# A change to a kernel

A Trainium2 kernel in Tile for eight cores. Each change is traced through the code before it is run; then its result is given, and at the end why.

## The inputs

From the reference program:

~~~python
D_MODEL = 1024
BATCH = 1
SEQ = 512
DEPTH = 1
N_META = 16
BLOCK_Q = 128
EPS = 1e-6
ROPE_THETA = 10000.0
ATT_HEADS = 8
Q_LORA = 256
KV_LORA = 128
QK_NOPE = 64
QK_ROPE = 32
V_HEAD = 64
D_ATT = ATT_HEADS * V_HEAD
D_CONV = D_MODEL - D_ATT
CONV_WIDTH = 3
D_MIX = D_ATT + D_CONV
IN_COLS = Q_LORA + KV_LORA + QK_ROPE + 3 * D_CONV
PEER_HEADS = 8
N_KEYS = 128
N_EXPERTS = N_KEYS * N_KEYS
D_KEY = 256
PEER_TOPK = 16
PEER_BLOCK = 64
kernel_name = 'hymba_mla_shortconv_peer_layer'
_drawn_inputs = setup_float32
def setup_float32(seed: int = 0) -> dict:
    key = jax.random.key(0)
    ks = jax.random.split(key, 24)
    f32 = jnp.float32
    def nrm(k, shape, scale):
        return jax.random.normal(k, shape, f32) * scale
    def gain(k, shape):
        return 1.0 + 0.02 * jax.random.normal(k, shape, f32)
    return {
        'x': nrm(ks[0], (BATCH, SEQ, D_MODEL), 1.0),
        'meta_tokens': nrm(ks[1], (N_META, D_MODEL), 1.0),
        'norm1_g': gain(ks[2], (DEPTH, D_MODEL)),
        'w_in': nrm(ks[3], (DEPTH, D_MODEL, IN_COLS), D_MODEL ** -0.5),
        'q_norm_g': gain(ks[4], (DEPTH, Q_LORA)),
        'w_uq': nrm(ks[5], (DEPTH, Q_LORA, ATT_HEADS * (QK_NOPE + QK_ROPE)), Q_LORA ** -0.5),
        'kv_norm_g': gain(ks[6], (DEPTH, KV_LORA)),
        'w_ukv': nrm(ks[7], (DEPTH, KV_LORA, ATT_HEADS * (QK_NOPE + V_HEAD)), KV_LORA ** -0.5),
        'conv_w': nrm(ks[8], (DEPTH, CONV_WIDTH, D_CONV), CONV_WIDTH ** -0.5),
        'conv_b': nrm(ks[9], (DEPTH, D_CONV), 0.01),
        'attn_out_g': gain(ks[10], (DEPTH, D_ATT)),
        'conv_out_g': gain(ks[11], (DEPTH, D_CONV)),
        'w_out': nrm(ks[12], (DEPTH, D_MIX, D_MODEL), D_MIX ** -0.5),
        'norm2_g': gain(ks[13], (DEPTH, D_MODEL)),
        'peer_w_query': nrm(ks[14], (DEPTH, D_MODEL, PEER_HEADS * D_KEY), D_MODEL ** -0.5),
        'peer_keys1': nrm(ks[15], (DEPTH, N_KEYS, D_KEY // 2), (D_KEY // 2) ** -0.5),
        'peer_keys2': nrm(ks[16], (DEPTH, N_KEYS, D_KEY // 2), (D_KEY // 2) ** -0.5),
        'peer_u': nrm(ks[17], (DEPTH, N_EXPERTS, D_MODEL), D_MODEL ** -0.5),
        'peer_v': nrm(ks[18], (DEPTH, N_EXPERTS, D_MODEL), PEER_HEADS ** -0.5),
        'final_g': gain(ks[19], (D_MODEL,)),
    }
def setup_float32(seed=0):
    import zlib
    import numpy as np
    out = dict(_drawn_inputs(seed))
    spreads = {}
    factors = {'q_norm_g': 3.458,
     'conv_b': 4.998,
     'attn_out_g': 9.913,
     'conv_out_g': 10.423,
     'norm2_g': 9.596,
     'final_g': 8.05}
    for name, (base, spread) in spreads.items():
        noise = np.random.default_rng([zlib.crc32(name.encode()), seed]).standard_normal(out[name].shape)
        drawn = base * np.exp(spread * noise) if base else spread * noise
        out[name] = __import__('jax').numpy.asarray(drawn.astype(out[name].dtype))
    for name, factor in factors.items():
        out[name] = (out[name] * factor).astype(out[name].dtype)
    return out
def setup_inputs():
    return {k: jnp.asarray(v).astype(jnp.bfloat16) for k, v in setup_float32(0).items()}
~~~

## The kernel

This version passes the check below. Parts that the changes do not touch are left out, as marked.

~~~python
from contextlib import ExitStack
import numpy as np
import ml_dtypes
from concourse import mybir
import concourse.bass as bass
BF = mybir.dt.bfloat16
F32 = mybir.dt.float32
U32 = mybir.dt.uint32
A = mybir.AluOpType
AF = mybir.ActivationFunctionType
AX = mybir.AxisListType
# ... lines 12 to 18 stand in the diff
        "meta_tokens": (ALL, None),
        "w_uq": (None, None, ALL),
        "w_ukv": (None, None, ALL),
        "peer_w_query": (None, None, ALL),
        "peer_u": (None, ALL, None),
        "peer_v": (None, ALL, None),
    }
def _tables():
    inv = 1.0 / (10000.0 ** (np.arange(0, 32, 2, dtype=np.float32) / np.float32(32)))
    inv = inv.astype(np.float32)
# ... lines 29 to 38 stand in the diff
        p = np.concatenate([16 + 64 * r + np.arange(64), 2 * r + np.arange(2)]).astype(np.float32)
# ... lines 40 to 70 stand in the diff
    with ExitStack() as st:
        sb = st.enter_context(tc.sbuf_pool(name="sb", bufs=1))
        ps = st.enter_context(tc.psum_pool(name="ps", bufs=1))
        early = tc.sbuf_pool(name="ea", bufs=1)
        ea = early.__enter__()
# ... lines 76 to 114 stand in the diff
        wo = ea.tile([128, 8, 1024], BF, name="wo")
        wq = sb.tile([128, 8, 256], BF, name="wq")
        uT = [sb.tile([128, 8, 128], BF, name="uT%d" % i) for i in range(16)]
        vv = sb.tile([128, 16, 1024], BF, name="vv")
        keys0 = sb.tile([128, 2, 128], BF, name="keys0")
        keysT = sb.tile([128, 2, 128], BF, name="keysT")
        fg = sb.tile([16, 1024], BF, name="fg")
        un = [None] * 16
        gate = [None]
        def load(out, in_):
            i_ = nc.sync.dma_start(out=out, in_=in_)
            if gate[0] is not None:
                after(i_, gate[0])
# ... lines 128 to 135 stand in the diff
        v_.memset(onesf[:], 1.0)
        o256 = sb.tile([128, 128], BF, name="o256")
        v_.memset(o256[:], 1.0 / 256)
        o128 = sb.tile([128, 128], BF, name="o128")
        v_.memset(o128[:], 1.0 / 128)
        ones = sb.tile([128, 128], BF, name="ones")
        v_.memset(ones[:], 1.0)
        o1024 = sb.tile([128, 128], BF, name="o1024")
        v_.memset(o1024[:], 1.0 / 1024)
        lat = ea.tile([128, 4, 66], BF, name="lat")
        v_.memset(lat[:], 0.0)
        Vt = ea.tile([128, 4, 128], BF, name="Vt")
        Vm = ea.tile([16, 128], BF, name="Vm")
        v_.memset(Vt[:], 1.0)
        v_.memset(Vm[:], 1.0)
        identf = ea.tile([66, 66], F32, name="identf")
        v_.tensor_copy(out=identf[:], in_=ident[0:66, 0:66])
        wkh = ea.tile([128, 128], BF, name="wkh")
        g_.memset(wkh[:], 0.0)
# ... lines 155 to 166 stand in the diff
            s_.activation(out, out, AF.Exp, scale=-0.5)
        junk = ea.tile([66, 1024], BF, name="junk")
        msq = ea.tile([66, 1], F32, name="msq")
        s_.activation(junk[:], xt[:], AF.Square, scale=1.0 / 32, accum_out=msq[:])
        r1 = ea.tile([66, 1], F32, name="r1")
        rsqrt_(r1[:], msq[:])
        g1p = pt("S01", [128, 8], BF)
        t_.transpose(g1p[:], g1r[:], ident[0:8, 0:8])
        g1 = ea.tile([128, 8], F32, name="g1")
        v_.tensor_copy(out=g1[:], in_=g1p[:])
        xps = pm([128, 8, 66], BF)
        for k in range(8):
            t_.transpose(xps[:, k, :], xt[:, k * 128:(k + 1) * 128], ident[0:66, 0:66])
        xTg = ea.tile([128, 8, 66], BF, name="xTg")
        v_.tensor_tensor(out=xTg[:], in0=xps[:], in1=g1[:].unsqueeze(2).broadcast_to([128, 8, 66]), op=A.mult)
        xTr = ea.tile([128, 8, 66], BF, name="xTr")
        s_.activation(xTr[:], xps[:], AF.Copy)
        dg = ea.tile([66, 66], F32, name="dg")
        v_.tensor_scalar(out=dg[:], in0=identf[:], scalar1=r1[:], scalar2=None, op0=A.mult)
        rps = pt("S2", [128, 66])
# ... lines 187 to 199 stand in the diff
                t_.matmul(lps[:, m, :], win[:, k, m * 128:(m + 1) * 128], xTg[:, k, :], start=(k == 0 and m == 0), stop=(k == 7 and m == 3))
        cc_ = ea.tile([128, 4, 66], F32, name="cc_")
        v_.tensor_tensor(out=cc_[:], in0=lps[:], in1=rbc[:].unsqueeze(1).broadcast_to([128, 4, 66]), op=A.mult)
        sq = ea.tile([128, 3, 66], BF, name="sq")
        s_.activation(sq[:], cc_[:, 0:3, :], AF.Square)
        sps = pt("S01", [128, 2, 66])
        t_.matmul(sps[:, 0, :], o256[:], sq[:, 0, :], start=True, stop=False)
        t_.matmul(sps[:, 0, :], o256[:], sq[:, 1, :], start=False, stop=True)
        t_.matmul(sps[:, 1, :], o128[:], sq[:, 2, :], start=True, stop=True)
        rs = ea.tile([128, 2, 66], F32, name="rs")
        rsqrt_(rs[:], sps[:])
        vps = pt("S2", [128, 23], BF)
        t_.transpose(vps[:], vecr[:], ident[0:23, 0:23])
        vec = sb.tile([128, 23], F32, name="vec")
        v_.tensor_copy(out=vec[:], in_=vps[:])
        kt1 = ea.tile([64, 66], F32, name="kt1")
        kt2 = ea.tile([64, 66], F32, name="kt2")
        v_.tensor_tensor(out=kt1[:], in0=cc_[0:64, 3, :], in1=tk[0:64, :], op=A.mult)
        v_.tensor_tensor(out=kt2[:], in0=cc_[64:128, 3, :], in1=tk[64:128, :], op=A.mult)
        v_.tensor_tensor(out=lat[0:64, 3, :], in0=kt1[:], in1=kt2[:], op=A.add)
# ... lines 220 to 232 stand in the diff
                     ins["w_out"][0, 512 * hf:512 * hf + 512, :].rearrange("(r p) c -> p r c", p=64)[:, 2 * q4:2 * q4 + 2, :])
        load(keys0[:, 0, :], ins["peer_keys1"][0])
        load(keys0[:, 1, :], ins["peer_keys2"][0])
        load(wq[:], ins["peer_w_query"][0].rearrange("(k p) c -> p k c", p=128))
        for i in range(N_PRE):
# ... lines 238 to 271 stand in the diff
            t_.matmul(vps1[64 * (r % 2):64 * (r % 2) + 64, r // 2, :], latA[:, r, 2, 0:64], wukv0[:, 64:128], start=True, stop=True)
        vps2 = pm([16, 64])
        t_.matmul(vps2[:], ckm[:], wukv0[:, 64:128], start=True, stop=True)
        s_.activation(Vt[:, :, 0:64], vps1[:], AF.Copy)
# ... lines 276 to 303 stand in the diff
            z_ = lz[:, qt * 128:(qt + 1) * 128]
            s_.activation(z_, po[64:128, :], AF.Ln)
# ... lines 306 to 328 stand in the diff
        v_.tensor_scalar(out=cva, in0=z[:, 2:514], scalar1=cw(2), scalar2=cw(3), op0=A.mult, op1=A.add)
        v_.scalar_tensor_tensor(out=cva, in0=z[:, 1:513], scalar=cw(1), in1=cva, op0=A.mult, op1=A.add)
        v_.scalar_tensor_tensor(out=cva, in0=z[:, 0:512], scalar=cw(0), in1=cva, op0=A.mult, op1=A.add)
# ... lines 332 to 337 stand in the diff
        v_.tensor_tensor(out=atg[:], in0=rcv[:], in1=vec[:, 7:15].unsqueeze(2).broadcast_to([128, 8, 64]), op=A.mult)
        mps = pm([128, 64])
        for k in range(8):
            t_.matmul(mps[:], blk, sqm[:, k, :], start=(k == 0), stop=(k == 7))
        rsm = ea.tile([128, 64], F32, name="rsm")
        rsqrt_(rsm[:], mps[:])
        mix = ea.tile([128, 8, 64], BF, name="mix")
        v_.tensor_tensor(out=mix[:], in0=atg[:], in1=rsm[:].unsqueeze(1).broadcast_to([128, 8, 64]), op=A.mult)
        wps = pm([128, 8, 64])
        for m in range(8):
            for k in range(8):
                t_.matmul(wps[:, m, :], wo[:, k, m * 128:(m + 1) * 128], mix[:, k, :], start=(k == 0), stop=(k == 7))
        h2 = ea.tile([128, 8, 64], F32, name="h2")
        v_.tensor_tensor(out=h2[:], in0=wps[:], in1=xTr[:, :, 0:64], op=A.add)
        sq2 = ea.tile([128, 8, 64], BF, name="sq2")
        s_.activation(sq2[:], h2[:], AF.Square)
        hg = ea.tile([128, 8, 64], F32, name="hg")
        v_.tensor_tensor(out=hg[:], in0=h2[:], in1=vec[:, 15:23].unsqueeze(2).broadcast_to([128, 8, 64]), op=A.mult)
        nps = pt("S2", [128, 64])
        for k in range(8):
# ... lines 358 to 375 stand in the diff
            load(vv[:, i, :], ins["peer_v"][0, i * 128:(i + 1) * 128, :])
        load(fg[:], ins["final_g"][:].unsqueeze(0).broadcast_to([16, 1024]))
        early.__exit__(None, None, None)
        wk = st.enter_context(tc.sbuf_pool(name="wk", bufs=2, reuse_waits="tile"))
        actg = [wk.tile([128, 4, 512], BF, name="act%d" % g, bufs=1) for g in range(4)]
# ... lines 381 to 392 stand in the diff
                    s_.activation(qo, qi, AF.Copy)
        def scores(c):
            sp = pm([128, 256])
            for h in range(2):
                t_.matmul(sp[:, h * 128:(h + 1) * 128], qT2[:, h, c, :], keysT[:, h, :], start=True, stop=True)
            sc = wk.tile([128, 2, 128], F32, name="sc%d" % c, bufs=1)
            s_.activation(sc[:].rearrange("p a b -> p (a b)"), sp[:], AF.Copy)
            return sc
        def topk(c, sc):
            v16 = wk.tile([128, 2, 16], F32, name="v16")
            i16 = wk.tile([128, 2, 16], U32, name="i16")
            rep = wk.tile([128, 2, 128], F32, name="rep")
            for h in range(2):
                v_.max(out=v16[:, h, 0:8], in_=sc[:, h, :])
                v_.max_index(out=i16[:, h, 0:8], in_max=v16[:, h, 0:8], in_values=sc[:, h, :])
                v_.match_replace(out=rep[:, h, :], in_to_replace=v16[:, h, 0:8], in_values=sc[:, h, :], imm_value=-3e38)
                v_.max(out=v16[:, h, 8:16], in_=rep[:, h, :])
                v_.max_index(out=i16[:, h, 8:16], in_max=v16[:, h, 8:16], in_values=rep[:, h, :])
            cand = wk.tile([128, 16, 16], F32, name="cand")
            v_.tensor_tensor(out=cand[:], in0=v16[:, 0, :].unsqueeze(2).broadcast_to([128, 16, 16]),
                             in1=v16[:, 1, :].unsqueeze(1).broadcast_to([128, 16, 16]), op=A.add)
            candf = cand[:].rearrange("p a b -> p (a b)")
            best = wk.tile([128, 16], F32, name="best")
            fl = wk.tile([128, 16], U32, name="fl")
            rep2 = wk.tile([128, 256], F32, name="rep2")
# ... lines 418 to 422 left out
            nb = wk.tile([128, 1], F32, name="nb")
            zz = wk.tile([128, 1], F32, name="zz")
            th = wk.tile([128, 16], F32, name="th")
            th1 = wk.tile([128, 16], F32, name="th1")
            ex = wk.tile([128, 16], F32, name="ex")
            v_.tensor_scalar(out=nb[:], in0=best[:, 0:1], scalar1=-0.5, scalar2=None, op0=A.mult)
            s_.activation(th[:], best[:], AF.Tanh, scale=0.5, bias=nb[:])
            ab = wk.tile([128, 2, 16], U32, name="ab")
            v_.tensor_scalar(out=ab[:, 0, :], in0=fl[:], scalar1=4, scalar2=None, op0=A.logical_shift_right)
            v_.tensor_scalar(out=ab[:, 1, :], in0=fl[:], scalar1=15, scalar2=None, op0=A.bitwise_and)
            abf = wk.tile([128, 2, 16], BF, name="abf")
            v_.tensor_copy(out=abf[:], in_=ab[:])
            i16f = wk.tile([128, 2, 16], BF, name="i16f")
            v_.tensor_copy(out=i16f[:], in_=i16[:])
            oh = wk.tile([128, 2, 16, 16], BF, name="oh")
            for h in range(2):
                v_.tensor_tensor(out=oh[:, h], in0=abf[:, h, :].unsqueeze(1).broadcast_to([128, 16, 16]), in1=iotaA, op=A.is_equal)
            v_.tensor_tensor(out=oh[:], in0=oh[:], in1=i16f[:].unsqueeze(3).broadcast_to([128, 2, 16, 16]), op=A.mult)
            exg = wk.tile([128, 3, 16], BF, name="exg")
            ef = wk.tile([128, 2, 16], F32, name="ef")
            v_.reduce_sum(out=ef[:], in_=oh[:].rearrange("p h a k -> p h k a"), axis=AX.X)
            v_.tensor_copy(out=exg[:, 0:2, :], in_=ef[:])
            v_.tensor_scalar(out=th1[:], in0=th[:], scalar1=-1.0, scalar2=1.0, op0=A.mult, op1=A.add)
            v_.reciprocal(out=th1[:], in_=th1[:])
            v_.scalar_tensor_tensor(out=ex[:], in0=th[:], scalar=1.0, in1=th1[:], op0=A.add, op1=A.mult)
            v_.reduce_sum(out=zz[:], in_=ex[:], axis=AX.X)
            v_.reciprocal(out=zz[:], in_=zz[:])
            v_.tensor_scalar(out=exg[:, 2, :], in0=ex[:], scalar1=zz[:], scalar2=None, op0=A.mult)
            er = wk.tile([16, 3, 8, 16], BF, name="er")
# ... lines 452 to 458 stand in the diff
            v_.tensor_copy(out=hk[:], in_=hp[:])
            ob = wk.tile([128, 128, 16], BF, name="ob")
            oa = wk.tile([128, 128, 16], BF, name="oa")
            bc = lambda a: hk[:, a, :].unsqueeze(1).broadcast_to([128, 128, 16])
            v_.tensor_tensor(out=ob[:], in0=iotaX[:], in1=bc(1), op=A.is_equal)
            v_.tensor_tensor(out=oa[:], in0=iotaX[:], in1=bc(0), op=A.is_equal)
            v_.tensor_tensor(out=oa[:], in0=oa[:], in1=bc(2), op=A.mult)
            return ob, oa
# ... lines 467 to 473 stand in the diff
                s_.activation(Gs[:, :, :, q4 * 4:q4 * 4 + 4].rearrange("p s i t -> p t s i"), gp[:].rearrange("p t (s i) -> p t s i", s=8), AF.Copy)
# ... lines 475 to 572 stand in the diff
~~~

## The check

Each version is built for the chip and then run in the instruction-level simulator with its race detector on. The run must end, and the outputs must be finite and agree with the reference within bounds. A version can fail by a data race, a semaphore race, a deadlock, NaN or inf, wrong values, a read of memory that it has not written, or a refusal by the build. The simulator fills memory that was never written with NaN and refuses most reads of bytes that still belong to an earlier tile. Tile gives a tile its slot at its first write; tiles of one tag take their slots in the order in which the code first writes them, while other ready work may be reordered; a deadlock over slots is found when the kernel is built.

## Change 1, to the kernel above

~~~diff
--- before.py
+++ after.py
@@ -12,7 +12,7 @@
 GR = [list(range(8))]
 ALL = ("core_a", "core_b", "hbm")
 EPS = 1e-6
-N_PRE = 8
+N_PRE = 10
 def input_shard_spec():
     return {
         "x": (None, ALL, None),
@@ -29,10 +29,7 @@
     row = np.arange(32) % 16
     pos = (np.arange(512) + 16).astype(np.float32)
     ang = (pos[None, :] * inv[row][:, None]).astype(np.float32)
-    tq = np.ones((128, 512), np.float32)
-    tq[0:32] = np.cos(ang)
-    tq[32:64] = np.sin(ang)
-    tq *= np.float32(96 ** -0.5)
+    tq = np.concatenate([np.cos(ang), np.sin(ang)]).astype(np.float32)
     tk = np.zeros((8, 128, 66), np.float32)
     row = np.arange(64) % 16
     for r in range(8):
@@ -40,31 +37,35 @@
         ang = (p[None, :] * inv[row][:, None]).astype(np.float32)
         tk[r, 0:64] = np.cos(ang)
         tk[r, 64:128] = np.sin(ang)
-    cb = np.zeros((128, 7, 128), np.float32)
+    cb = np.zeros((128, 5, 128), np.float32)
     i = np.arange(128)
-    cb[:, 0] = np.where(i[None, :] <= i[:, None], 0.0, -1e30)
-    cb[:, 1] = cb[:, 0].T
-    cb[:, 2] = i[None, :]
-    cb[:, 3, 0:16] = (i[:, None] % 16) == np.arange(16)[None, :]
-    cb[:, 4:6] = np.repeat(np.arange(16), 16).reshape(2, 128)
-    cb[:, 6] = ((i[:, None] // 64) == (i[None, :] // 64)) / 512.0
+    mk = np.zeros((128, 2, 128), np.float32)
+    mk[:, 0] = np.where(i[None, :] <= i[:, None], 0.0, -1e30)
+    mk[:, 1] = mk[:, 0].T
+    cb[:, 0] = i[None, :]
+    cb[:, 1, 0:16] = (i[:, None] % 16) == np.arange(16)[None, :]
+    cb[:, 2:4] = np.repeat(np.arange(16), 16).reshape(2, 128)
+    cb[:, 4] = ((i[:, None] // 64) == (i[None, :] // 64)) / 512.0
     id_ = np.eye(128, dtype=np.float32)
-    return tq, tk, cb.astype(ml_dtypes.bfloat16), id_.astype(ml_dtypes.bfloat16)
+    return tq, tk, cb.astype(ml_dtypes.bfloat16), mk.astype(ml_dtypes.bfloat16), id_.astype(ml_dtypes.bfloat16)
 def kernel(tc, ins, outs):
     nc = tc.nc
     v_, s_, g_, t_ = nc.vector, nc.scalar, nc.gpsimd, nc.tensor
-    tq_np, tk_np, cb_np, id_np = _tables()
+    tq_np, tk_np, cb_np, mk_np, id_np = _tables()
     tq_d = nc.inline_tensor(tq_np, "tab_q")
     tk_d = nc.inline_tensor(tk_np, "tab_k")
     cb_d = nc.inline_tensor(cb_np, "tab_c")
+    mk_d = nc.inline_tensor(mk_np, "tab_m")
     id_d = nc.inline_tensor(id_np, "tab_i")
     pid = nc.sync.partition_id()
-    def bcast(shared_out, src, pattern, kind):
-        with tc.collective(replica_groups=GR, shared_outs=[shared_out], sems=1) as cc:
-            (recv,) = cc.sems
-            inc = cc.remote_dma_broadcast_einops(shared_out, src, remote_sem=recv, **{kind: pattern})
-            cc.wait_inc(recv, inc, acquire=[shared_out])
+    def bcasts(*jobs):
+        with tc.collective(replica_groups=GR, shared_outs=[j[0] for j in jobs], sems=len(jobs)) as cc:
+            incs = [cc.remote_dma_broadcast_einops(o, i, remote_sem=sem, **{kind: pat}) for (o, i, pat, kind), sem in zip(jobs, cc.sems)]
+            for (o, _, _, _), sem, inc in zip(jobs, cc.sems, incs):
+                cc.wait_inc(sem, inc, acquire=[o])
             return cc.triggers[-1]
+    def bcast(*job):
+        return bcasts(job)
     def after(inst, dep):
         tc.add_manual_dep(inst.ins, dep.ins.name, mybir.DependencyInfo(mybir.DependencyClass.Sync, mybir.DependencyReason.DATA), reason="order")
         return inst
@@ -76,39 +77,40 @@
         def pt(tag, shape, dt=F32, bufs=1):
             return ps.tile(shape, dt, name="ps_" + tag, tag=tag, bufs=bufs)
         def pm(shape, dt=F32):
-            return pt("m", shape, dt, 2)
-        s_.preload_act_table_set("natural_log_exp_and_others")
+            return pt("m", shape, dt, 3)
         xt = ea.tile([66, 1024], BF, name="xt")
-        nc.sync.dma_start(out=xt[0:64, :], in_=ins["x"][0])
-        nc.sync.dma_start(out=xt[64:66, :], in_=ins["meta_tokens"][:, :])
+        win = ea.tile([128, 8, 512], BF, name="win")
+        wsrc = ins["w_in"][0].rearrange("(k p) c -> p k c", p=128)
+        g1r = ea.tile([8, 128], BF, name="g1r")
         ident_t = sb.tile([128, 128], BF, name="ident")
         ident = ident_t[:]
-        nc.sync.dma_start(out=ident, in_=id_d[:])
-        g1r = ea.tile([8, 128], BF, name="g1r")
-        nc.sync.dma_start(out=g1r[:], in_=ins["norm1_g"][0].rearrange("(k p) -> k p", p=128))
-        win = ea.tile([128, 8, 512], BF, name="win")
-        wsrc = ins["w_in"][0].rearrange("(k p) c -> p k c", p=128)
-        for h in range(2):
-            nc.sync.dma_start(out=win[:, 4 * h:4 * h + 4, 0:416], in_=wsrc[:, 4 * h:4 * h + 4, 0:416])
         vecr = ea.tile([23, 128], BF, name="vecr")
         v_.memset(vecr[:], 0.0)
+        nc.sync.dma_start(out=xt[0:64, :], in_=ins["x"][0])
+        s_.dma_start(out=xt[64:66, :], in_=ins["meta_tokens"][:, :])
+        s_.dma_start(out=ident, in_=id_d[:])
+        g_.dma_start(out=g1r[:], in_=ins["norm1_g"][0].rearrange("(k p) -> k p", p=128))
+        nc.sync.dma_start(out=win[:, 0:4, 0:416], in_=wsrc[:, 0:4, 0:416])
+        nc.sync.dma_start(out=win[:, 4:8, 0:416], in_=wsrc[:, 4:8, 0:416])
+        s_.preload_act_table_set("natural_log_exp_and_others")
         s_.dma_start(out=vecr[0:2, :], in_=ins["q_norm_g"][0].rearrange("(k p) -> k p", p=128))
         s_.dma_start(out=vecr[2:3, :], in_=ins["kv_norm_g"][:, :])
         tk = ea.tile([128, 66], F32, name="tk")
         nc.sync.dma_start(out=tk[:], in_=tk_d[bass.ds(pid, 1)].rearrange("o p f -> (o p) f"))
+        nc.sync.dma_start(out=vecr[3:6, 64:128], in_=ins["conv_w"][0][:, bass.ds(pid * 64, 64)])
+        nc.sync.dma_start(out=vecr[6:7, 64:128], in_=ins["conv_b"][:, bass.ds(pid * 64, 64)])
         wuq0 = ea.tile([128, 2, 96], BF, name="wuq0")
         nc.sync.dma_start(out=wuq0[:], in_=ins["w_uq"][0].rearrange("(k p) c -> p k c", p=128))
         wukv0 = ea.tile([128, 128], BF, name="wukv0")
         nc.sync.dma_start(out=wukv0[:], in_=ins["w_ukv"][0])
+        tq = ea.tile([64, 512], F32, name="tq")
+        nc.sync.dma_start(out=tq[:], in_=tq_d[:])
+        mk = ea.tile([128, 2, 128], BF, name="mk")
+        nc.sync.dma_start(out=mk[:], in_=mk_d[:])
         wcv = ea.tile([128, 8, 192], BF, name="wcv")
         for slot, part in ((0, 1), (1, 0), (2, 2)):
             nc.sync.dma_start(out=wcv[:, :, slot * 64:slot * 64 + 64], in_=wsrc[:, :, bass.ds(pid * 64 + (416 + part * 512), 64)])
-        nc.sync.dma_start(out=vecr[3:6, 64:128], in_=ins["conv_w"][0][:, bass.ds(pid * 64, 64)])
-        nc.sync.dma_start(out=vecr[6:7, 64:128], in_=ins["conv_b"][:, bass.ds(pid * 64, 64)])
-        tq = ea.tile([128, 512], F32, name="tq")
-        nc.sync.dma_start(out=tq[:], in_=tq_d[:])
-        cb = sb.tile([128, 7, 128], BF, name="cb")
-        nc.sync.dma_start(out=cb[:], in_=cb_d[:])
+        cb = sb.tile([128, 5, 128], BF, name="cb")
         g_.dma_start(out=vecr[7:15, 0:64], in_=ins["attn_out_g"][0].rearrange("(k p) -> k p", p=64))
         g_.dma_start(out=vecr[7:15, 64:128], in_=ins["conv_out_g"][0].rearrange("(k p) -> k p", p=64))
         g_.dma_start(out=vecr[15:23, :], in_=ins["norm2_g"][0].rearrange("(k p) -> k p", p=128))
@@ -128,8 +130,9 @@
         def load_u(i):
             un[i] = sb.tile([128, 1024], BF, name="un", bufs=N_PRE)
             load(un[i][:], ins["peer_u"][0, i * 128:(i + 1) * 128, :])
-        maskq, maskk, iota, sel, blk = (cb[:, i, :] for i in (0, 1, 2, 3, 6))
-        iotaA = cb[:, 4:6, :].rearrange("p a (b k) -> p (a b) k", k=16)
+        maskq, maskk = mk[:, 0, :], mk[:, 1, :]
+        iota, sel, blk = cb[:, 0, :], cb[:, 1, :], cb[:, 4, :]
+        iotaA = cb[:, 2:4, :].rearrange("p a (b k) -> p (a b) k", k=16)
         epst = sb.tile([128, 1], F32, name="epst")
         v_.memset(epst[:], EPS)
         onesf = ea.tile([66, 128], F32, name="onesf")
@@ -155,12 +158,6 @@
         ek = ea.tile([64, 128], BF, name="ek")
         g_.memset(ek[:], 0.0)
         g_.tensor_copy(out=ek[:, 0:64], in_=ident[0:64, 0:64])
-        wqh = ea.tile([128, 2, 128], BF, name="wqh")
-        g_.tensor_copy(out=wqh[:, :, 0:32], in_=wuq0[:, :, 64:96])
-        g_.tensor_scalar(out=wqh[:, :, 32:48], in0=wuq0[:, :, 80:96], scalar1=-1.0, scalar2=None, op0=A.mult)
-        g_.tensor_copy(out=wqh[:, :, 48:64], in_=wuq0[:, :, 64:80])
-        g_.tensor_copy(out=wqh[:, :, 64:128], in_=wuq0[:, :, 0:64])
-        g_.tensor_copy(out=wkh[:, 64:128], in_=wukv0[:, 0:64])
         def rsqrt_(out, in_):
             p = in_.shape[0]
             s_.activation(out, in_, AF.Ln, bias=epst[0:p, :])
@@ -187,13 +184,23 @@
         t_.matmul(rps[:], onesf[:], dg[:], start=True, stop=True)
         rbc = ea.tile([128, 66], F32, name="rbc")
         s_.activation(rbc[:], rps[:], AF.Copy)
+        xn = ea.tile([128, 8, 66], BF, name="xn")
+        xng = ea.tile([128, 8, 66], F32, name="xng")
+        g_.tensor_tensor(out=xng[:], in0=xTr[:], in1=rbc[:].unsqueeze(1).broadcast_to([128, 8, 66]), op=A.mult)
+        g_.tensor_tensor(out=xn[:], in0=xng[:], in1=g1[:].unsqueeze(2).broadcast_to([128, 8, 66]), op=A.mult)
+        wqh = ea.tile([128, 2, 128], BF, name="wqh")
+        g_.tensor_copy(out=wqh[:, :, 0:32], in_=wuq0[:, :, 64:96])
+        g_.tensor_scalar(out=wqh[:, :, 32:48], in0=wuq0[:, :, 80:96], scalar1=-1.0, scalar2=None, op0=A.mult)
+        g_.tensor_copy(out=wqh[:, :, 48:64], in_=wuq0[:, :, 64:80])
+        g_.tensor_copy(out=wqh[:, :, 64:128], in_=wuq0[:, :, 0:64])
+        g_.tensor_copy(out=wkh[:, 64:128], in_=wukv0[:, 0:64])
         for h in range(2):
             ks = slice(4 * h, 4 * h + 4)
-            g_.tensor_copy(out=win[:, ks, 416:448], in_=win[:, ks, 384:416])
+            v_.tensor_copy(out=win[:, ks, 416:448], in_=win[:, ks, 384:416])
             v_.tensor_scalar(out=win[:, ks, 448:464], in0=win[:, ks, 400:416], scalar1=-1.0, scalar2=None, op0=A.mult)
-            g_.tensor_copy(out=win[:, ks, 464:480], in_=win[:, ks, 384:400])
+            v_.tensor_copy(out=win[:, ks, 464:480], in_=win[:, ks, 384:400])
             v_.tensor_scalar(out=win[:, ks, 480:496], in0=win[:, ks, 400:416], scalar1=-1.0, scalar2=None, op0=A.mult)
-            g_.tensor_copy(out=win[:, ks, 496:512], in_=win[:, ks, 384:400])
+            v_.tensor_copy(out=win[:, ks, 496:512], in_=win[:, ks, 384:400])
         lps = pm([128, 4, 66])
         for k in range(8):
             for m in range(4):
@@ -220,13 +227,9 @@
         for c in range(3):
             v_.scalar_tensor_tensor(out=lat[:, c, :], in0=cc_[:, c, :], scalar=vec[:, c:c + 1], in1=rs[:, c // 2, :], op0=A.mult, op1=A.mult)
         latA = ea.tile([128, 8, 4, 66], BF, name="latA")
-        gate[0] = bcast(latA[:], lat[:], "R p c t -> S p R c t", "repeat")
-        xn = ea.tile([128, 8, 66], BF, name="xn")
-        xng = ea.tile([128, 8, 66], F32, name="xng")
-        g_.tensor_tensor(out=xng[:], in0=xTr[:], in1=rbc[:].unsqueeze(1).broadcast_to([128, 8, 66]), op=A.mult)
-        g_.tensor_tensor(out=xn[:], in0=xng[:], in1=g1[:].unsqueeze(2).broadcast_to([128, 8, 66]), op=A.mult)
         xA = ea.tile([128, 8, 8, 66], BF, name="xA")
-        gate[0] = bcast(xA[:], xn[:], "R p c t -> S p R c t", "repeat")
+        gate[0] = bcasts((latA[:], lat[:], "R p c t -> S p R c t", "repeat"), (xA[:], xn[:], "R p c t -> S p R c t", "repeat"))
+        load(cb[:], cb_d[:])
         for q4 in range(4):
             for hf in range(2):
                 load(wo[64 * hf:64 * hf + 64, 2 * q4:2 * q4 + 2, :],
@@ -238,34 +241,43 @@
             load_u(i)
         iotaX = sb.tile([128, 128, 16], BF, name="iotaX")
         g_.tensor_copy(out=iotaX[:], in_=iota.unsqueeze(2).broadcast_to([128, 128, 16]))
+        cA = pt("c0", [128, 512])
+        cB = pt("c1", [128, 512])
+        def conv_k(k):
+            t_.matmul(cA[:], wcv[:, k, 0:128], xA[:, :, k, 0:64], start=(k == 0), stop=(k == 7))
+            t_.matmul(cB[0:64, :], wcv[:, k, 128:192], xA[:, :, k, 0:64], start=(k == 0), stop=(k == 7))
+        scale = float(96 ** -0.5)
         qps = pm([128, 512])
         for k in range(2):
             t_.matmul(qps[:], wqh[:, k, :], latA[:, :, k, 0:64], start=(k == 0), stop=(k == 1))
         qT = ea.tile([128, 512], BF, name="qT")
-        v_.tensor_tensor(out=qT[:], in0=qps[:], in1=tq[:], op=A.mult)
+        v_.tensor_tensor(out=qT[0:64, :], in0=qps[0:64, :], in1=tq[:], op=A.mult)
+        s_.activation(qT[64:128, :], qps[64:128, :], AF.Copy)
         kT = ea.tile([128, 528], BF, name="kT")
         kp1 = pm([128, 512])
-        kp2 = pt("S01", [128, 16])
+        kp2 = pt("S3", [128, 16])
+        t_.matmul(kp2[:], wkh[:], latA[:, :, 2, 64:66], start=True, stop=False)
+        t_.matmul(kp2[:], ek[:], latA[0:64, :, 3, 64:66], start=False, stop=True)
         t_.matmul(kp1[:], wkh[:], latA[:, :, 2, 0:64], start=True, stop=False)
         t_.matmul(kp1[:], ek[:], latA[0:64, :, 3, 0:64], start=False, stop=True)
-        t_.matmul(kp2[:], wkh[:], latA[:, :, 2, 64:66], start=True, stop=False)
-        t_.matmul(kp2[:], ek[:], latA[0:64, :, 3, 64:66], start=False, stop=True)
-        s_.activation(kT[:, 512:528], kp2[:], AF.Copy)
-        s_.activation(kT[:, 0:512], kp1[:], AF.Copy)
+        v_.tensor_copy(out=kT[:, 512:528], in_=kp2[:])
+        v_.tensor_copy(out=kT[:, 256:512], in_=kp1[:, 256:512])
+        s_.activation(kT[:, 0:256], kp1[:, 0:256], AF.Copy)
         ckm = ea.tile([128, 16], BF, name="ckm")
         g_.tensor_copy(out=ckm[:].rearrange("p (r t) -> p r t", r=8), in_=latA[:, :, 2, 64:66])
         s01 = pt("S01", [128, 512])
         s2 = pt("S2", [128, 512])
-        s3 = pt("S3", [128, 1024])
-        sreg = [s01[:, 0:144], s01[:, 144:416], s2[:, 0:400], s3[:, 496:1024]]
+        s3 = pt("S3", [128, 512])
+        sreg = [s01[:, 0:128], s01[:, 128:384], s2[:, 0:384], s3[:]]
+        qs = [qT[:, qt * 128:(qt + 1) * 128] for qt in range(4)]
         for qt in range(4):
-            q_ = qT[:, qt * 128:(qt + 1) * 128]
+            t_.matmul(s01[:, 384 + 16 * qt:400 + 16 * qt], qs[qt], kT[:, 512:528], start=True, stop=True)
+        for qt in range(4):
             sp = sreg[qt]
-            t_.matmul(sp[:, 0:16], q_, kT[:, 512:528], start=True, stop=True)
             if qt:
-                t_.matmul(sp[:, 16:16 + 128 * qt], q_, kT[:, 0:128 * qt], start=True, stop=True)
-            dst = sp[:, 16 + 128 * qt:144 + 128 * qt]
-            t_.matmul(dst, q_, kT[:, 128 * qt:128 * qt + 128], start=True, stop=False)
+                t_.matmul(sp[:, 0:128 * qt], qs[qt], kT[:, 0:128 * qt], start=True, stop=True)
+            dst = sp[:, 128 * qt:128 * qt + 128]
+            t_.matmul(dst, qs[qt], kT[:, 128 * qt:128 * qt + 128], start=True, stop=False)
             t_.matmul(dst, ident, maskq, start=False, stop=True)
         vps1 = pm([128, 4, 64])
         for r in range(8):
@@ -276,28 +288,34 @@
         s_.activation(Vm[:, 0:64], vps2[:], AF.Copy)
         dm = ea.tile([128, 4, 128], BF, name="dm")
         mx = ea.tile([128, 4], F32, name="mx")
+        mxm = ea.tile([128, 4], F32, name="mxm")
+        nmx = ea.tile([128, 4], F32, name="nmx")
         pay = ea.tile([128, 8, 64], BF, name="pay")
         lz = ea.tile([64, 512], F32, name="lz")
+        v_.reduce_max(out=mxm[:], in_=s01[:, 384:448].rearrange("p (a b) -> p a b", a=4), axis=AX.X)
         for qt in range(4):
-            v_.reduce_max(out=mx[:, qt:qt + 1], in_=sreg[qt], axis=AX.X)
-            v_.tensor_scalar(out=dm[:, qt, :], in0=ident, scalar1=mx[:, qt:qt + 1], scalar2=-1.0, op0=A.mult, op1=A.mult)
-            q_ = qT[:, qt * 128:(qt + 1) * 128]
+            c_ = slice(qt, qt + 1)
+            v_.reduce_max(out=mx[:, c_], in_=sreg[qt], axis=AX.X)
+            v_.tensor_scalar(out=nmx[:, c_], in0=mx[:, c_], scalar1=mxm[:, c_], scalar2=-1.0, op0=A.max, op1=A.mult)
+            v_.tensor_scalar(out=dm[:, qt, :], in0=ident, scalar1=nmx[:, c_], scalar2=None, op0=A.mult)
             n = (qt + 1) * 128
             sT = pm([128, 512])
-            om = sT[0:16, n:n + 128] if qt < 3 else s01[0:16, 128:256]
+            om = sT[0:16, n:n + 128] if qt < 3 else s01[0:16, 0:128]
             for kt in range(qt + 1):
                 o = sT[:, kt * 128:(kt + 1) * 128]
-                t_.matmul(o, kT[:, kt * 128:(kt + 1) * 128], q_, start=True, stop=False)
+                t_.matmul(o, kT[:, kt * 128:(kt + 1) * 128], qs[qt], start=True, stop=False)
                 if kt == qt:
                     t_.matmul(o, ident, maskk, start=False, stop=False)
                 t_.matmul(o, ones[:], dm[:, qt, :], start=False, stop=True)
-            t_.matmul(om, kT[:, 512:528], q_, start=True, stop=False)
+            t_.matmul(om, kT[:, 512:528], qs[qt], start=True, stop=False)
             t_.matmul(om, ones[:, 0:16], dm[:, qt, :], start=False, stop=True)
             pT = ea.tile([128, n], BF, name="pT%d" % qt)
             pTm = ea.tile([16, 128], BF, name="pTm%d" % qt)
-            s_.activation(pTm[:], om, AF.Exp)
-            s_.activation(pT[:], sT[:, 0:n], AF.Exp)
-            po = s3[:, qt * 128:(qt + 1) * 128] if qt < 3 else s01[:, 0:128]
+            s_.activation(pTm[:], om, AF.Exp, scale=scale)
+            s_.activation(pT[:], sT[:, 0:n], AF.Exp, scale=scale)
+            conv_k(2 * qt)
+            conv_k(2 * qt + 1)
+            po = sT[:, 0:128]
             t_.matmul(po, Vm[:], pTm[:], start=True, stop=False)
             for kt in range(qt + 1):
                 t_.matmul(po, Vt[:, kt, :], pT[:, kt * 128:(kt + 1) * 128], start=False, stop=(kt == qt))
@@ -306,23 +324,17 @@
             s_.activation(z_, z_, AF.Exp, scale=-1.0)
             v_.tensor_tensor(out=pay[0:64, 2 * qt:2 * qt + 2, :], in0=po[0:64, :].rearrange("p (s t) -> p s t", s=2),
                              in1=z_.rearrange("p (s t) -> p s t", s=2), op=A.mult)
-        cA = pt("c0", [128, 512])
-        cB = pt("c1", [64, 512])
-        cM = pm([128, 4])
         for k in range(8):
-            t_.matmul(cA[:], wcv[:, k, 0:128], xA[:, :, k, 0:64], start=(k == 0), stop=(k == 7))
-            t_.matmul(cB[:], wcv[:, k, 128:192], xA[:, :, k, 0:64], start=(k == 0), stop=(k == 7))
+            t_.matmul(cB[64:128, 0:2], wcv[:, k, 0:64], xA[:, 7, k, 64:66], start=(k == 0), stop=(k == 7))
         for k in range(8):
-            t_.matmul(cM[0:64, 0:2], wcv[:, k, 0:64], xA[:, 7, k, 64:66], start=(k == 0), stop=(k == 7))
-        for k in range(8):
-            t_.matmul(cM[0:64, 2:4], wcv[:, k, 128:192], xA[:, 7, k, 64:66], start=(k == 0), stop=(k == 7))
-        us = ea.tile([64, 514], F32, name="us")
-        s_.activation(us[:, 2:514], cB[:], AF.Copy)
-        s_.activation(us[:, 0:2], cM[0:64, 2:4], AF.Copy)
+            t_.matmul(cB[64:128, 2:4], wcv[:, k, 128:192], xA[:, 7, k, 64:66], start=(k == 0), stop=(k == 7))
+        us = ea.tile([128, 514], F32, name="us")
+        s_.activation(us[64:128, 0:2], cB[64:128, 2:4], AF.Copy)
+        s_.activation(us[0:64, 2:514], cB[0:64, :], AF.Copy)
         zf = ea.tile([128, 514], F32, name="zf")
         z = zf[64:128, :]
-        v_.tensor_tensor(out=z[:, 0:2], in0=cM[0:64, 0:2], in1=us[:, 0:2], op=A.mult)
-        v_.tensor_tensor(out=z[:, 2:514], in0=cA[0:64, :], in1=us[:, 2:514], op=A.mult)
+        v_.tensor_tensor(out=z[:, 0:2], in0=cB[64:128, 0:2], in1=us[64:128, 0:2], op=A.mult)
+        v_.tensor_tensor(out=z[:, 2:514], in0=cA[0:64, :], in1=us[0:64, 2:514], op=A.mult)
         cvf = ea.tile([128, 512], F32, name="cvf")
         cva = cvf[64:128, :]
         cw = lambda i: vec[64:128, 3 + i:4 + i]
@@ -332,6 +344,16 @@
         v_.tensor_tensor(out=pay[64:128, :, :].rearrange("p s t -> p (s t)"), in0=cA[64:128, :], in1=cva, op=A.mult)
         rcv = ea.tile([128, 8, 64], BF, name="rcv")
         bcast(rcv[:], pay[:], "R p S f -> S p R f", "rearrange")
+        def trans(i, eng):
+            up = pt("c%d" % (i % 2), [128, 8, 128], BF)
+            for k in range(8):
+                t_.transpose(up[:, k, :], un[i][:, k * 128:(k + 1) * 128], ident)
+            if eng is v_:
+                v_.tensor_copy(out=uT[i][:], in_=up[:])
+            else:
+                s_.activation(uT[i][:], up[:], AF.Copy)
+        for i in range(4):
+            trans(i, (v_, s_)[i % 2])
         sqm = ea.tile([128, 8, 64], BF, name="sqm")
         s_.activation(sqm[:], rcv[:], AF.Square)
         atg = ea.tile([128, 8, 64], F32, name="atg")
@@ -358,18 +380,23 @@
             t_.matmul(nps[:], o1024[:], sq2[:, k, :], start=(k == 0), stop=(k == 7))
         rs2 = ea.tile([128, 64], F32, name="rs2")
         rsqrt_(rs2[:], nps[:])
-        X2 = []
+        X2, x2 = [], []
         for hf in range(2):
-            x2 = ea.tile([128, 4, 64], BF, name="x2_%d" % hf)
-            v_.tensor_tensor(out=x2[:], in0=hg[:, 4 * hf:4 * hf + 4, :], in1=rs2[:].unsqueeze(1).broadcast_to([128, 4, 64]), op=A.mult)
-            xx = sb.tile([128, 8, 4, 64], BF, name="X2_%d" % hf)
-            gate[0] = bcast(xx[:], x2[:], "R p k t -> S p R k t", "repeat")
-            X2.append(xx)
+            x2.append(ea.tile([128, 4, 64], BF, name="x2_%d" % hf))
+            v_.tensor_tensor(out=x2[hf][:], in0=hg[:, 4 * hf:4 * hf + 4, :], in1=rs2[:].unsqueeze(1).broadcast_to([128, 4, 64]), op=A.mult)
+            X2.append(sb.tile([128, 8, 4, 64], BF, name="X2_%d" % hf))
+        gate[0] = bcasts(*((X2[hf][:], x2[hf][:], "R p k t -> S p R k t", "repeat") for hf in range(2)))
         X2k = lambda k: X2[k // 4][:, :, k % 4, :]
         h2hi = sb.tile([128, 8, 64], BF, name="h2hi")
         h2lo = sb.tile([128, 8, 64], BF, name="h2lo")
         v_.tensor_copy(out=h2hi[:], in_=h2[:])
         v_.tensor_tensor(out=h2lo[:], in0=h2[:], in1=h2hi[:], op=A.subtract)
+        kps = pt("S01", [128, 2, 128], BF)
+        for h in range(2):
+            t_.transpose(kps[:, h, :], keys0[:, h, :], ident)
+        v_.tensor_copy(out=keysT[:], in_=kps[:])
+        for i in range(4, N_PRE):
+            trans(i, v_)
         for i in range(N_PRE, 16):
             load_u(i)
         for i in range(16):
@@ -381,12 +408,16 @@
         qT2 = wk.tile([128, 2, 4, 128], BF, name="qT2", bufs=1)
         hks, obs, oas, Gr, yrs = {}, {}, {}, {}, {}
         def queries():
+            qp = [pm([128, 512]) for _ in range(2)]
+            a0 = pm([128, 512])
+            for ks in (range(0, 4), range(4, 8)):
+                for h in range(2):
+                    for k in ks:
+                        t_.matmul(qp[h][:], wq[:, k, h * 128:(h + 1) * 128], X2k(k), start=(k == 0), stop=(k == 7))
+                m1(0, a0, ks)
             for h in range(2):
-                qp = pm([128, 512])
-                for k in range(8):
-                    t_.matmul(qp[:], wq[:, k, h * 128:(h + 1) * 128], X2k(k), start=(k == 0), stop=(k == 7))
                 qo = qT2[:, h].rearrange("p c (r t) -> p r c t", r=8)
-                qi = qp[:].rearrange("p (r c t) -> p r c t", r=8, c=4)
+                qi = qp[h][:].rearrange("p (r c t) -> p r c t", r=8, c=4)
                 if h:
                     v_.tensor_copy(out=qo, in_=qi)
                 else:
@@ -452,7 +483,7 @@
             bcast(er[:], exg[:], "R (S p) a k -> S p a R k", "rearrange")
             return er
         def onehots(c, er):
-            hp = pt("S2", [128, 3, 16], BF)
+            hp = pt("c1", [128, 3, 16], BF)
             for a in range(3):
                 t_.transpose(hp[:, a, :], er[:, a].rearrange("p h k -> p (h k)"), ident[0:16, 0:16])
             hk = wk.tile([128, 3, 16], BF, name="hk")
@@ -467,7 +498,7 @@
         def gates(c, ob, oa):
             Gs = wk.tile([128, 8, 16, 16], BF, name="Gs")
             for q4 in range(4):
-                gp = pt(("S01", "S2")[q4 % 2], [128, 4, 128])
+                gp = pt(("S01", "S2", "S3", "c0")[q4], [128, 4, 128])
                 for q in range(4):
                     tt = q4 * 4 + q
                     t_.matmul(gp[:, q, :], ob[:, :, tt], oa[:, :, tt], start=True, stop=True)
@@ -475,98 +506,112 @@
             gr = wk.tile([128, 8, 16, 16], BF, name="gr%d" % c, bufs=1)
             bcast(gr[:].rearrange("p r i t -> p r (i t)"), Gs[:].rearrange("p r i t -> p r (i t)"), "R p S f -> S p R f", "rearrange")
             return gr
-        def trans(i):
-            up = pt("c%d" % (i % 2), [128, 8, 128], BF)
-            for k in range(8):
-                t_.transpose(up[:, k, :], un[i][:, k * 128:(k + 1) * 128], ident)
-            if i < N_PRE:
-                v_.tensor_copy(out=uT[i][:], in_=up[:])
-            else:
-                s_.activation(uT[i][:], up[:], AF.Copy)
-        def m1(i):
-            ap_ = pm([128, 512])
-            for k in range(8):
+        def m1(i, ap_=None, ks=range(8)):
+            if ap_ is None:
+                ap_ = pm([128, 512])
+            for k in ks:
                 t_.matmul(ap_[:], uT[i][:, k, :], X2k(k), start=(k == 0), stop=(k == 7))
-            return s_.activation(actg[i // 4][:, i % 4, :], ap_[:], AF.Gelu_apprx_tanh)
+            if 7 in ks:
+                return s_.activation(actg[i // 4][:, i % 4, :], ap_[:], AF.Gelu_apprx_tanh)
+        def gated(c):
+            GA = []
+            for g in range(4):
+                ga = wk.tile([128, 4, 8, 16], BF, name="GA%d" % g)
+                v_.tensor_tensor(out=ga[:], in0=Gr[c][:, :, 4 * g:4 * g + 4, :].rearrange("p r i t -> p i r t"),
+                                 in1=actg[g][:].rearrange("p i (r t) -> p i r t", r=8)[:, :, :, c * 16:(c + 1) * 16], op=A.mult)
+                GA.append(ga)
+            return GA
+        def m2_mm(GA, op_, hs):
+            for i in range(16):
+                for h in hs:
+                    t_.matmul(op_[h], GA[i // 4][:, i % 4].rearrange("p r t -> p (r t)"), vv[:, i, h * 512:(h + 1) * 512], start=(i == 0), stop=(i == 15))
+        def m2_out(c):
+            return [pm([128, 512])[:] for h in range(2)] if c % 2 == 0 else [pt("c%d" % h, [128, 512])[:] for h in range(2)]
         def m2(c):
-            if c % 2 == 0:
-                o2 = pt("S3", [128, 1024])
-                op_ = [o2[:, 0:512], o2[:, 512:1024]]
-            else:
-                op_ = [pt("c%d" % h, [128, 512])[:] for h in range(2)]
-            for g in range(4):
-                GA = wk.tile([128, 4, 8, 16], BF, name="GA%d" % g)
-                v_.tensor_tensor(out=GA[:], in0=Gr[c][:, :, 4 * g:4 * g + 4, :].rearrange("p r i t -> p i r t"),
-                                 in1=actg[g][:].rearrange("p i (r t) -> p i r t", r=8)[:, :, :, c * 16:(c + 1) * 16], op=A.mult)
-                for i in range(4):
-                    for h in range(2):
-                        t_.matmul(op_[h], GA[:, i].rearrange("p r t -> p (r t)"), vv[:, 4 * g + i, h * 512:(h + 1) * 512],
-                                  start=(g + i == 0), stop=(g + i == 6))
+            op_ = m2_out(c)
+            m2_mm(gated(c), op_, (0, 1))
             y = wk.tile([128, 1024], BF, name="y")
             s_.activation(y[:, 0:512], op_[0], AF.Copy)
             v_.tensor_copy(out=y[:, 512:1024], in_=op_[1])
             yr = wk.tile([128, 1024], BF, name="yr")
             bcast(yr[:], y[:], "R (S p) f -> S (R p) f", "rearrange")
-            return yr
-        def final(c, yr):
-            fins = []
-            tags = ("S01", "S2")
-            ss = wk.tile([16, 2], F32, name="ss")
-            for h in range(2):
-                fp = pt(tags[h], [16, 512])
-                for q in range(4):
-                    m = h * 4 + q
-                    o = fp[:, q * 128:(q + 1) * 128]
-                    t_.matmul(o, h2hi[:, m, c * 16:(c + 1) * 16], ident, start=True, stop=False)
-                    t_.matmul(o, h2lo[:, m, c * 16:(c + 1) * 16], ident, start=False, stop=False)
-                    t_.matmul(o, sel[:, 0:16], yr[:, m * 128:(m + 1) * 128], start=False, stop=True)
-                fj = wk.tile([16, 512], BF, name="fj")
-                s_.activation(fj[:], fp[:], AF.Square, scale=1.0 / 32, accum_out=ss[:, h:h + 1])
-                fins.append(fp)
+            return [yr[:, 0:512], yr[:, 512:1024]]
+        def m2_half(c, GA, op_, h):
+            m2_mm(GA, op_, (h,))
+            y = wk.tile([128, 512], BF, name="yh%d" % h, bufs=1)
+            s_.activation(y[:, 0:256], op_[h][:, 0:256], AF.Copy)
+            v_.tensor_copy(out=y[:, 256:512], in_=op_[h][:, 256:512])
+            yr = wk.tile([128, 512], BF, name="yrh%d" % h, bufs=1)
+            bcast(yr[:], y[:], "R (S p) f -> S (R p) f", "rearrange")
+            return yr[:]
+        def resid(c, h):
+            fp = pt(("S01", "S2")[h], [16, 512])
+            for q in range(4):
+                m = h * 4 + q
+                o = fp[:, q * 128:(q + 1) * 128]
+                t_.matmul(o, h2hi[:, m, c * 16:(c + 1) * 16], ident, start=(q == 0), stop=False)
+                t_.matmul(o, h2lo[:, m, c * 16:(c + 1) * 16], ident, start=False, stop=False)
+            return fp
+        def reduce_(c, h, fp, yr, ss):
+            t_.matmul(fp[:], sel[:, 0:16], yr, start=False, stop=True)
+            fj = wk.tile([16, 512], BF, name="fj")
+            s_.activation(fj[:], fp[:], AF.Square, scale=1.0 / 32, accum_out=ss[:, h:h + 1])
+        def prescale(fp):
+            f0 = wk.tile([16, 512], F32, name="f0")
+            v_.tensor_tensor(out=f0[:], in0=fp[:], in1=fg[:, 0:512], op=A.mult)
+            return f0
+        def finish(c, f0, fp, ss):
             rf = wk.tile([16, 1], F32, name="rf")
             v_.tensor_tensor(out=rf[:], in0=ss[:, 0:1], in1=ss[:, 1:2], op=A.add)
             rsqrt_(rf[:], rf[:])
             of = wk.tile([16, 1024], BF, name="of")
-            for h in range(2):
-                v_.scalar_tensor_tensor(out=of[:, h * 512:(h + 1) * 512], in0=fins[h][:], scalar=rf[:], in1=fg[:, h * 512:(h + 1) * 512], op0=A.mult, op1=A.mult)
+            s_.activation(of[:, 0:512], f0[:], AF.Copy, scale=rf[:])
+            v_.scalar_tensor_tensor(out=of[:, 512:1024], in0=fp[:], scalar=rf[:], in1=fg[:, 512:1024], op0=A.mult, op1=A.mult)
             oall = wk.tile([128, 1024], BF, name="oall")
             bcast(oall[:], of[:], "R p f -> S (R p) f", "repeat")
             dst = outs[0][0].rearrange("(r c t) d -> c r t d", r=8, c=4)[c]
             nc.sync.dma_start(out=dst, in_=oall[:])
+        def final(c, yr):
+            ss = wk.tile([16, 2], F32, name="ss")
+            fps = [resid(c, h) for h in range(2)]
+            for h in range(2):
+                reduce_(c, h, fps[h], yr[h], ss)
+            finish(c, prescale(fps[0]), fps[1], ss)
         with tc.manual_schedule(engines={mybir.EngineType.PE}):
-            kps = pm([128, 2, 128], BF)
-            for h in range(2):
-                t_.transpose(kps[:, h, :], keys0[:, h, :], ident)
-            v_.tensor_copy(out=keysT[:], in_=kps[:])
-            for i in range(N_PRE):
-                trans(i)
             queries()
             scs = [scores(c) for c in range(4)]
             ers = [topk(0, scs[0])]
-            oh = {}
-            trans(N_PRE)
-            for i in range(16):
-                if i + 1 < 16 and i + 1 > N_PRE:
-                    trans(i + 1)
+            oh, yr = {}, {}
+            trans(N_PRE, s_)
+            for i in range(1, 16):
+                if N_PRE <= i < 15:
+                    trans(i + 1, s_)
                 last_gelu = m1(i)
-                if i in (6, 9, 12):
-                    c = (i - 6) // 3
+                if i in (3, 6, 9):
+                    ers.append(topk(i // 3, scs[i // 3]))
+                if i in (8, 12, 15):
+                    c = (8, 12, 15).index(i)
                     oh[c] = onehots(c, ers[c])
-                if i in (3, 6, 9):
-                    c = i // 3
-                    ers.append(topk(c, scs[c]))
-                if i in (8, 11, 14):
-                    c = (i - 8) // 3
+                if i in (10, 14):
+                    c = (10, 14).index(i)
                     Gr[c] = gates(c, *oh[c])
+            after(s_.preload_act_table_set("natural_log_exp_and_others"), last_gelu)
+            yr[0] = m2(0)
+            Gr[2] = gates(2, *oh[2])
             oh[3] = onehots(3, ers[3])
-            after(s_.preload_act_table_set("natural_log_exp_and_others"), last_gelu)
-            yr = {}
-            yr[0] = m2(0)
+            yr[1] = m2(1)
             Gr[3] = gates(3, *oh[3])
-            yr[1] = m2(1)
             final(0, yr[0])
             yr[2] = m2(2)
             final(1, yr[1])
-            yr[3] = m2(3)
+            GA, op_ = gated(3), m2_out(3)
+            y0 = m2_half(3, GA, op_, 0)
             final(2, yr[2])
-            final(3, yr[3])
+            y1 = m2_half(3, GA, op_, 1)
+            ss = wk.tile([16, 2], F32, name="ss")
+            fp0 = resid(3, 0)
+            reduce_(3, 0, fp0, y0, ss)
+            f0 = prescale(fp0)
+            fp1 = resid(3, 1)
+            reduce_(3, 1, fp1, y1, ss)
+            finish(3, f0, fp1, ss)
~~~

### Trace

1. Hunks in order.
- `N_PRE` 8 to 10 (tag `un`). Tables: `tq` 64 rows unscaled, masks moved from `cb` to `mk`.
- `bcasts` puts several broadcasts in one collective, one semaphore each.
- Tag `m` goes from 2 to 3 banks; input DMAs are spread over three queues; `cb` is loaded later.
- `wqh`, `xn` and the `win` copies move between places and engines; `latA` and `xA` share a collective.
- Attention: `kp2` on S3, meta scores at `s01[:, 384:448]`, `mxm`/`nmx`, exp with `scale`, `po` inside `sT`, and `conv_k` interleaved.
- `cM` becomes `cB[64:128]`; `us` has 128 rows.
- `trans` is moved earlier; the X2 broadcasts are paired; `keysT` is built earlier.
- `queries` is interleaved with `m1(0)`; `hp` is on c1; gates use S01, S2, S3, c0.
- The tail gains `m2_half`, `resid`, `reduce_`, `prescale` and `finish`, with new tags `yh0/1`, `yrh0/1` and `f0`. The PE order is new.

2. PSUM count. S01, S2 and S3 take one bank each, because `s3` is now [128, 512] fp32 = 2048 bytes. Tag m takes 3, c0 and c1 one each: 8 banks. `up` is 8*128*2 = 2048 bytes. No `[128, 1024]` fp32 tile remains on S3, so the count fits.

3. Is any `mk` or `cb` byte read before it is written? `mk` is filled by `nc.sync.dma_start(out=mk[:], in_=mk_d[:])` before `maskq` is used. `cb` is filled by `load(cb[:], cb_d[:])`, and its first reader is the `iotaX` copy further down. `blk`, `sel` and `iotaA` now index 4, 1 and 2:4, which matches the table. Both are covered.

4. `bcasts`: `zip(jobs, cc.sems)` pairs each job with its own receive semaphore, and `cc.wait_inc(sem, inc, acquire=[o])` acquires the matching output. `bcast(*job)` passes one 4-tuple. Two transfers of one `bcasts` call never count on one semaphore, so no increment of one can meet the wait of the other.

5. Attention numbers. Formerly every row of `qT` carried 96^-0.5 from `tq`; now rows 0:64 get cos/sin alone, rows 64:128 a plain copy, and the factor enters at `AF.Exp, scale=scale`. The maximum is `max(mx, mxm) * -1`, also unscaled, so the exponent is scale*(s - max), as before. For qt=0, `sreg[0]` is columns 0:128 of s01 and meta is 384:400; for qt=3 the bank s3 holds 0:384 plus the diagonal 384:512. Regions do not overlap. A start clears bits over the bank, but each two-matmul group is adjacent and finished groups keep their data, per the Trainium skill's page on PSUM.

6. Does `po = sT[:, 0:128]` destroy scores? Its matmuls consume `pTm` and `pT`, which are produced by the two exps that read `om` and `sT[:, 0:n]`. At qt=1 n is 256 and om is 256:384; both reads precede. The tracked dependency closes it.

7. Conv: `conv_k(2*qt)` and `conv_k(2*qt+1)` give k = 0..7, start at 0 and stop at 7, in banks c0 and c1. `cB[64:128, 0:2]` uses quadrants 2 and 3 while the main group uses 0 and 1. The second small group starts after the first ends. `us[64:128, 0:2]` and `us[0:64, 2:514]` are both written before `z` reads them, and each `z` op has only one SBUF input.

8. `trans`: 0..3 early, 4..9 before the loads, 10 before the loop, and i=10..14 give 11..15. `load_u(10..15)` takes slots of `un[0..5]`, whose transposes are already issued. Every `uT` is written. `queries` holds qp[0], qp[1] and a0 in the three m slots, and k 0..3 then 4..7 completes all three.

9. Slot cycle on `er` (2 slots)? `er[2]` waits for `onehots(0)` at i=8, which needs only `er[0]`. `er[3]` waits for `onehots(1)` at i=12, and the PE work before it, gates(0) at i=10, needs only `oh[0]` and `Gs`. `ob`/`oa` of onehots(2) need gates(0); those of onehots(3) need gates(1) at i=14. There is no cycle.

10. Tail accumulation: in `resid` the first matmul of q=0 has start, and q=1..3 find clear bits and overwrite; `h2lo` then adds, and the 512-wide `sel` matmul adds onto set bits. That gives the right sum. `f0` is already multiplied by `fg[:, 0:512]`, so `scale=rf` finishes it.

11. Space, since tags grew in pools that live together. `sb` in bytes per partition: wq 4096, uT 32768, vv 32768, keys0 and keysT 1024, fg 2048, un 10*2048 = 20480, cb 1280, ident 256, epst 32, four constants 1024, vec 96, iotaX 4096, X2 8192, h2hi and h2lo 2048. Sum: 110208.

12. `wk`, two slots unless `bufs=1`: act 16384, qT2 2048, sc 4096; v16, i16, rep, cand, best, fl, rep2 6912; nb, zz, th, th1, ex 512; ab, abf, i16f, oh, exg, ef 3008; er 1536; hk 192; ob and oa 16384; Gs 8192; gr 16384; GA 8192; y and yr 8192; yh and yrh 4096; ss 64, fj 2048, f0 4096, rf 64, of 4096, oall 4096. Sum: 110592.

13. Together 220800 bytes. The Trainium skill's SBUF page gives 224 KiB active less 16 KiB of descriptor scratch, about 208 KiB = 212992. The excess is 7808 bytes. Cross-check with the passing version: minus 4096 (un), minus 4096 (yh, yrh), minus 4096 (f0), plus 512 (cb) gives 209024, which fits by 3968. The figures agree with the earlier version passing. The 16-row tiles `f0`, `of` and `fg` still reserve their bytes on all partitions. Lines 418 to 422 could only add.

14. Can `ea` lend its room? It is already closed by `early.__exit__` before `wk` opens, so the sum above is `sb` plus `wk` only; `un` stays in `sb` to the end.

15. Weighing: synchronisation, banks, slots and arithmetic closed. The one open fault is space, met at build on every schedule. The forecast is a refusal for lack of SBUF; the remaining doubt is the exact limit of the allocator.

Verdict before the run: the build refuses it (chance of passing: 14 in 100).

### Result

The version was refused by the build.

~~~text
ValueError: Not enough space for pool "wk" with 108 kb per partition, max_allocated=0 in MemoryType.SB. There was 100.21875 kb per partition left
Pool allocated at kernel.py:448
~~~

## Trying a fix

Step 13 found this fault. Pool "wk" asks 108 kb, step 12's 110592 bytes; 100.21875 kb, or 102624, are left. The excess is 7968 bytes, 160 above step 13's figure. The new `yh`, `yrh` and `f0` tags take 8192; a repair must supply 7968 through slot sharing.

~~~diff
--- before.py
+++ after.py
@@ -433,5 +433,5 @@
             v16 = wk.tile([128, 2, 16], F32, name="v16")
             i16 = wk.tile([128, 2, 16], U32, name="i16")
-            rep = wk.tile([128, 2, 128], F32, name="rep")
+            rep = wk.tile([128, 2, 128], F32, name="rep", bufs=1)
             for h in range(2):
                 v_.max(out=v16[:, h, 0:8], in_=sc[:, h, :])
@@ -539,8 +539,8 @@
         def m2_half(c, GA, op_, h):
             m2_mm(GA, op_, (h,))
-            y = wk.tile([128, 512], BF, name="yh%d" % h, bufs=1)
+            y = wk.tile([128, 512], BF, name="y")
             s_.activation(y[:, 0:256], op_[h][:, 0:256], AF.Copy)
             v_.tensor_copy(out=y[:, 256:512], in_=op_[h][:, 256:512])
-            yr = wk.tile([128, 512], BF, name="yrh%d" % h, bufs=1)
+            yr = wk.tile([128, 512], BF, name="yr")
             bcast(yr[:], y[:], "R (S p) f -> S (R p) f", "rearrange")
             return yr[:]
@@ -555,8 +555,8 @@
         def reduce_(c, h, fp, yr, ss):
             t_.matmul(fp[:], sel[:, 0:16], yr, start=False, stop=True)
-            fj = wk.tile([16, 512], BF, name="fj")
+            fj = wk.tile([16, 512], BF, name="fj", bufs=1)
             s_.activation(fj[:], fp[:], AF.Square, scale=1.0 / 32, accum_out=ss[:, h:h + 1])
         def prescale(fp):
-            f0 = wk.tile([16, 512], F32, name="f0")
+            f0 = wk.tile([16, 512], F32, name="f0", bufs=1)
             v_.tensor_tensor(out=f0[:], in0=fp[:], in1=fg[:, 0:512], op=A.mult)
             return f0
~~~

Sharing `y` and `yr` frees 4096 bytes, `f0` 2048, `fj` and `rep` 1024 each: 8192 in all, so "wk" needs 100 kb and 224 bytes remain. `yrh1` now waits for `final(2)`, which the code issues before it; `f0` waits for the previous `finish`, which needs no later matmul. No cycle follows. The remaining risk is the thin margin and a fault in the tail or attention that the refusal hid. Chance of passing: 79 in 100.

The patched version passed the check.

The run confirms that the five edits together fit and leave no fault that the check sees; it was not run on a chip. The patch cures the shortage and keeps `N_PRE = 10` and the half-wise tail. Against "a repair must supply 7968 through slot sharing": half of its 8192 bytes comes from dropped second slots. No run tested one edit alone. `of` or `oall` at `bufs=1` would widen the margin.

## Why change 1 failed

The rule comes from the message: a pool must fit in what the open pools leave. When `wk` opens, `early.__exit__` has closed `ea`, but `sb` stays open.

Before the change 3808 bytes were free. `N_PRE = 10`, the `yh` and `yrh` tiles and the two slots of `f0` add 4096 bytes each, and the smaller `cb` gives back 512. The net growth of 11776 bytes exceeds that room by 7968.

On a chip. The build refuses this version, so no program exists and nothing reaches a chip.

The trace in hindsight. Steps 11 to 13 decided it, and their sums for `wk` and `sb` recount.

Step 13 takes the limit 160 bytes too high, which makes two of its figures false. The first is "The excess is 7808 bytes". The true excess is 160 bytes larger, because `sb` plus the reported remainder is 212832 and not the 212992 taken as the limit. For the same reason "fits by 3968" is really 3808. The message does not say where the 160 bytes go.

The result settles the doubt about the allocator's limit, and the exact match of step 12's sum suggests that the left-out lines 418 to 422 add no tile. Step 14 holds: the bytes of `ea` are already in the reported remainder, so it has no further room to lend. The trace named no second fault, and the patched version passed without showing one.

To carry over. When a change adds tiles or raises `bufs` in a kernel near the SBUF limit, add up every pool open at the same time in bytes per partition, with each tag multiplied by its slots and small-row tiles counted at full width. Leave a few hundred bytes of doubt about the exact limit.
